# A change to a kernel

A Trainium2 kernel in Tile. Each change is traced through the code before it is run; then its result is given, and at the end why.

## The inputs

From the reference program:

~~~python
D_MODEL = 1024
BATCH = 1
SEQ = 128
DEPTH = 2
DEC_BATCH = 1
DEC_SEQ = 1024
PAST_LEN = 128
GRID_W = 64
N_EVEN = (DEPTH + 1) // 2
N_ODD = DEPTH // 2
HEAD_DIM = 64
ATTN_WIDTH = D_MODEL // 2
N_Q_HEADS = ATTN_WIDTH // HEAD_DIM
N_KV_HEADS = N_Q_HEADS // 4
Q_PER_KV = N_Q_HEADS // N_KV_HEADS
KV_WIDTH = N_KV_HEADS * HEAD_DIM
CONV_WIDTH = D_MODEL - ATTN_WIDTH
WINDOW = 128
BLOCK = 128
ROPE_BASE = 10000.0
ROPE_FREQS = HEAD_DIM // 4
ATTN_SCALE = HEAD_DIM ** -0.5
NEG = -1e30
POOL_WIDTH = D_MODEL
POOL_SIZES = (2, 4, 8, 16)
N_POOL_GROUPS = len(POOL_SIZES)
POOL_GROUP = POOL_WIDTH // N_POOL_GROUPS
EPS = 1e-6
EVEN_SIZES = (CONV_WIDTH, CONV_WIDTH, CONV_WIDTH, CONV_WIDTH, ATTN_WIDTH, KV_WIDTH, KV_WIDTH, ATTN_WIDTH)
EVEN_IN = sum(EVEN_SIZES)
EVEN_SPLITS = tuple(int(s) for s in np.cumsum(EVEN_SIZES)[:-1])
ODD_IN = 2 * POOL_WIDTH
kernel_name = "hybrid_diffusion_prefix_conv_swa_pool_step"
_first_inputs = setup_inputs
_narrow_inputs = setup_inputs
~~~

The reference program's inputs, by name, type and shape:

~~~text
x_prompt: float32 [1, 128, 1024]
x_sample: float32 [1, 1024, 1024]
cache_k: float32 [1, 1, 128, 2, 64]
cache_v: float32 [1, 1, 128, 2, 64]
c: float32 [1, 1024]
c_ctx: float32 [1024]
ada_w_e: float32 [1, 1024, 3072]
ada_b_e: float32 [1, 3072]
norm_g_e: float32 [1, 1024]
w_in_e: float32 [1, 1024, 3328]
conv_w: float32 [1, 3, 512]
conv_b: float32 [1, 512]
q_norm_g: float32 [1, 64]
k_norm_g: float32 [1, 64]
sink: float32 [1, 8]
w_out_e: float32 [1, 1024, 1024]
ada_w_o: float32 [1, 1024, 3072]
ada_b_o: float32 [1, 3072]
norm_g_o: float32 [1, 1024]
w_in_o: float32 [1, 1024, 2048]
pool_w: float32 [1, 4, 256, 256]
pool_scale: float32 [1, 1024]
w_out_o: float32 [1, 1024, 1024]
~~~

## The kernel

This version passes the check below. Parts that the changes do not touch are left out, as marked.

~~~python
from contextlib import ExitStack
import numpy as np
import concourse.bass as bass
import concourse.tile as tile
from concourse import mybir
from concourse._compat import with_exitstack
F32 = mybir.dt.float32
F32R = mybir.dt.float32r
AF = mybir.ActivationFunctionType
ALU = mybir.AluOpType
AX = mybir.AxisListType
PSUM = bass.MemoryType.PSUM
DRAM = bass.MemoryType.DRAM
P = 128
D = 1024
KT = D // P
NT = 9
CH = 384
NCH = 3
TOK = NT * P
NB = 8
EPS = 1e-6
NEG = -1e30
R_BE, R_GE, R_BO, R_GO, R_CW, R_CB, R_PS, R_END = 0, 24, 32, 56, 64, 76, 80, 88
U0, U1, UW = 8, 152, 1184
def f32(ap):
    return ap.bitcast(F32)
class Clock:
    def __init__(self):
        self.t, self.q, self.every = 0, {}, []
    def later(self, k, fn):
        self.q.setdefault(self.t + k, []).append(fn)
    def at(self, t, fn):
        self.q.setdefault(t, []).append(fn)
    def tick(self):
        self.t += 1
        for fn in self.q.pop(self.t, ()):
            fn()
        for fn in self.every:
            fn(self.t)
    def drain(self):
        while self.q:
            self.tick()
@with_exitstack
def trunk(ctx, tc, i, o):
    nc = tc.nc
    ctx.enter_context(tc.manual_schedule())
    S = ctx.enter_context(tc.tile_pool(name="S", bufs=1))
    ps = ctx.enter_context(tc.tile_pool(name="ps", bufs=1, space=PSUM))
    dram = ctx.enter_context(tc.tile_pool(name="dram", bufs=1, space=DRAM))
    V, A, T, G, Q = nc.vector, nc.scalar, nc.tensor, nc.gpsimd, nc.sync
    ck = Clock()
    later, tick = ck.later, ck.tick
    def acc(n=512):
        return ps.tile([P, n], F32, tag="acc", bufs=2, name="acc")
    def ptr(shape, dt=F32):
        return ps.tile(shape, dt, tag="tr", bufs=3, name="tr")
    def psc(n=512):
        return ps.tile([P, n], F32, tag="sc", bufs=2, name="sc")
    def po():
        return ps.tile([P, 512], F32, tag="o", bufs=1, name="po")
    def tt():
        return S.tile([P, 1024], F32, tag="t", bufs=2, name="t")
    def raw():
        return S.tile([P, 1024], F32, tag="raw", bufs=2, name="raw")
    def half_tile():
        return S.tile([P, 512], F32, tag="sg", bufs=2, name="sg")
    def wide():
        return S.tile([P, TOK], F32, tag="wide", bufs=1, name="wide")
    def split(hi, lo, src, eng=V):
        A.copy(hi, src)
        eng.tensor_tensor(out=lo, in0=src, in1=f32(hi), op=ALU.subtract)
    ident = S.tile([P, P], F32, name="ident")
    identr = S.tile([P, P], F32R, name="identr")
    ones2 = S.tile([P, 2], F32, name="ones2")
    onesr = S.tile([P, 2], F32R, name="onesr")
# ... lines 77 to 83 stand in the diff
    gains = S.tile([P, 2, 64], F32, name="gains")
    sinkb = S.tile([P, 8], F32, name="sinkb")
    nsink = S.tile([P, 8], F32, name="nsink")
# ... lines 87 to 92 stand in the diff
    s1_e = L.tile([P, KT, 2], F32, name="s1_e")
    sh_o = S.tile([P, KT, 2], F32, name="sh_o")
    s1_o = S.tile([P, KT, 2], F32, name="s1_o")
    V.memset(epsc, EPS)
    V.memset(ones2, 1.0)
    V.tensor_copy(onesr, ones2)
    def load_rows(dst, r0, src):
        Q.dma_start(out=dst[r0:r0 + src.shape[0], :], in_=src)
    def vec(name):
        return i[name].rearrange("a (k p) -> (a k) p", p=P)
    load_rows(crow, 0, i["c_ctx"].rearrange("(k p) -> k p", p=P))
    load_rows(crow, 8, vec("c"))
    Q.dma_start(out=ident, in_=i["k_ident"])
    xs_dram, xp_dram = i["x_sample"][0], i["x_prompt"][0]
    def x_rows(src_p, src_s, t):
        return src_p if t == 0 else src_s[(t - 1) * P:t * P, :]
    def rsqrt(r, sq, scale, n, eng=G):
        m = S.tile([P, 10], F32, tag="nm_", bufs=2, name="nm_")[:, :n]
        eng.tensor_scalar(out=m, in0=sq, scalar1=scale, scalar2=EPS, op0=ALU.mult, op1=ALU.add)
        A.activation(r, sq, AF.Sqrt, scale=scale, bias=epsc)
        V.reciprocal(out=r, in_=r)
        eng.tensor_tensor(out=m, in0=m, in1=r, op=ALU.mult)
        eng.tensor_tensor(out=m, in0=m, in1=r, op=ALU.mult)
        eng.tensor_scalar(out=m, in0=m, scalar1=-0.5, scalar2=1.5, op0=ALU.mult, op1=ALU.add)
        eng.tensor_tensor(out=r, in0=r, in1=m, op=ALU.mult)
    def preload(fn):
        A.activation(ss[:, 15:16], epsc, fn)
    class Stream:
        def __init__(self, srcs, eng=G):
            self.eng = eng
            self.srcs, self.n_f, self.n_s, self.raws, self.w = srcs, 0, 0, {}, {}
            self.limit = len(srcs)
        def fetch(self, upto):
            while self.n_f < min(upto, self.limit):
                r = raw()
                src = self.srcs[self.n_f]
                v = r.rearrange("p (a b) -> p a b", a=src.shape[1])
                Q.dma_start(out=v, in_=src)
                self.raws[self.n_f] = v
                self.n_f += 1
        def split(self, upto, pieces=1, home=None, eng=None):
            while self.n_s < min(upto, self.limit):
                self.fetch(self.n_s + 1)
                r = self.raws.pop(self.n_s)
                pool, th, tl, bufs = home or (S, "hi", "lo", 2)
                wh = pool.tile(list(r.shape), F32R, tag=th, bufs=bufs, name="wh")
                wl = pool.tile(list(r.shape), F32R, tag=tl, bufs=bufs, name="wl")
                n = KT // pieces
                for k in range(0, KT, n):
                    split(wh[:, k:k + n], wl[:, k:k + n], r[:, k:k + n], eng or self.eng)
                self.w[self.n_s] = (wh, wl)
                self.n_s += 1
                self.fetch(self.n_s + 2)
        def start(self, k):
            self.split(k + 1)
            return self.w.pop(k)
    def wsrc(w, c0, n=P):
        return w[:, c0:c0 + n].rearrange("(k p) c -> p k c", p=P)
    def mm3(p, kt, lh, ll, rh, rl, first, last):
        T.matmul(p, lh, rh, start=first, stop=False)
        T.matmul(p, lh, rl, start=False, stop=False)
        T.matmul(p, ll, rh, start=False, stop=last)
    def zchunk(w, c, hh, hl, done):
        wh, wl = w
        p = acc(CH)
        sl = slice(c * CH, (c + 1) * CH)
        for kt in range(KT):
            mm3(p, kt, wh[:, kt, :], wl[:, kt, :], hh[:, kt, sl], hl[:, kt, sl], kt == 0, kt == KT - 1)
            if kt == KT - 1:
                later(2, lambda: done(c, p))
            if kt % 2 == 1:
                tick()
    def ztile(st, job, hh, hl, done, chunks=range(NCH)):
        w = st.start(job)
        later(3, lambda: st.split(job + 2))
        for c in chunks:
            zchunk(w, c, hh, hl, done)
    win = i["w_in_e"][0]
    C_BG, C_CG, C_XS, C_GA, C_Q, C_GB = 0, 512, 1024, 1536, 2048, 2816
    even_jobs = [("cg", 0), ("xs", 0), ("bg", 0)] + [("ga", j) for j in range(4)]
    even_jobs += [(part, j) for j in range(1, 4) for part in ("bg", "cg", "xs")] + [("gb", j) for j in range(4)]
    c0_of = {"bg": C_BG, "cg": C_CG, "xs": C_XS, "ga": C_GA, "gb": C_GB}
    st_e = Stream([wsrc(win, c0_of[part] + j * P) for part, j in even_jobs])
    X0 = S.tile([P, 4, 1024], F32, tag="y", bufs=2, name="X0")
# ... lines 177 to 213 stand in the diff
    def square(t):
        A.activation(junk, xt[t], AF.Square, accum_out=ss[:, t:t + 1])
    def inv_rms(c, eng=G):
        t0 = 3 * c
        rsqrt(rstd[:, t0:t0 + 3], ss[:, t0:t0 + 3], 1.0 / D, 3, eng)
    def normed(t, act=False):
        if act:
            A.activation(xt[t], xt[t], AF.Copy, scale=rstd[:, t:t + 1])
# ... lines 222 to 230 stand in the diff
                split(h_[:, a:a + n], l_[:, a:a + n], r[:, k * D + a:k * D + a + n], V)
            ah[kt, k], al[kt, k] = h_, l_
# ... lines 233 to 245 stand in the diff
            if c % 2:
                V.tensor_copy(dst, pa[c][:4, :])
            else:
                A.copy(dst, pa[c][:4, :])
            for k in range(4 * c, 4 * c + 4):
                T.transpose(p[:, 4 * k:4 * k + 4], r[:, k * P:(k + 1) * P], ident[:4, :4])
        m = L.tile([P, 2 * KT, 2], F32, name="m")
        bc = lambda ap: ap.unsqueeze(2).to_broadcast([P, KT, 2])
        V.reduce_sum(m, p.rearrange("p (k h c) -> p k c h", h=2, c=2), axis=AX.X)
        V.tensor_tensor(out=s1_e, in0=m[:, KT:], in1=bc(bp1), op=ALU.add)
        V.tensor_tensor(out=s1_e, in0=s1_e, in1=bc(colT[:, R_GE:R_GE + 8]), op=ALU.mult)
        V.tensor_tensor(out=sh_e, in0=m[:, :KT], in1=bc(colT[:, R_BE:R_BE + 8]), op=ALU.add)
    xps = {}
    def x_T(c, kt):
        p = ptr([P, 3, P])
        for k in range(3):
            T.transpose(p[:, k, :], xt[3 * c + k][:, kt * P:(kt + 1) * P], ident)
        xps[c, kt] = p.rearrange("p a b -> p (a b)")
    xT0 = L.tile([P, KT, CH], F32, name="xT0")
    def keep(kt):
        p = xps.pop((0, kt))
        if kt % 2:
            V.tensor_copy(xT0[:, kt, :], p)
        else:
            A.copy(xT0[:, kt, :], p)
    hts = {}
    def modulate(c, kt):
        p = xT0[:, kt, :] if c == 0 else xps.pop((c, kt))
# ... lines 274 to 280 stand in the diff
    def h_split(c, kt):
# ... lines 282 to 289 stand in the diff
    for t in range(3):
        normed(t)
# ... lines 292 to 304 stand in the diff
                x_T(0, k)
                keep(k)
# ... lines 307 to 312 stand in the diff
    a0 = {}
    def first_done(c):
        for n, fn in enumerate((conv_cg, conv_xs)):
            fn(0, c, a0[c][n])
    def first_tiles():
        square(3)
        square(4)
        modulate(*order_0[0])
        modulate(*order_0[1])
        h_split(*order_0[0])
        st_e.split(2, eng=V)
        w01.append(st_e.start(1))
        extra = {0: [lambda: square(5)], 1: [lambda: inv_rms(1)], 2: [lambda: normed(3, True)], 3: [lambda: normed(4, True)], 4: [lambda: normed(5)],
                 6: [lambda: square(6)], 7: [lambda: square(7)], 8: [lambda: square(8)], 9: [lambda: inv_rms(2)],
                 10: [lambda: normed(6)], 11: [lambda: normed(7)], 12: [lambda: normed(8)], 15: [lambda: st_e.split(3, eng=V)]}
        for n, (c, kt) in enumerate(order_0):
            if kt == 0:
                get = psc if c == 1 else acc
# ... lines 331 to 337 stand in the diff
                x_T(*order_0[n + 3])
            if n + 1 < len(order_0):
                h_split(*order_0[n + 1])
            if n + 2 < len(order_0):
                modulate(*order_0[n + 2])
            for f in extra.get(n, ()):
                f()
            tick()
    cv = {}
    def cs_(c):
        return slice(c * CH, (c + 1) * CH)
    def conv_cg(j, c, z):
        if c == 0:
            cv["p"] = wide()
        A.copy(cv["p"][:, cs_(c)], z)
    def conv_piece(j, c):
        p, y = cv["p"], yc[:, j, :]
        w0_, w1_, w2_ = (colT[:, R_CW + 4 * k + j:R_CW + 4 * k + j + 1] for k in range(3))
        lo, hi = c * CH, (c + 1) * CH
        d = y[:, lo:hi] if j == 0 else half_tile()[:, :CH]
        A.activation(d, p[:, lo:hi], AF.Identity, scale=w1_, bias=colT[:, R_CB + j:R_CB + j + 1])
        def taps():
            for s0, s1 in ((0, P), (P, TOK)):
                for k, w in ((-1, w0_), (1, w2_)):
                    a, b = max(lo, s0, s0 - k), min(hi, s1, s1 - k)
                    if a < b:
                        V.scalar_tensor_tensor(out=d[:, a - lo:b - lo], in0=p[:, a + k:b + k], scalar=w, in1=d[:, a - lo:b - lo], op0=ALU.mult, op1=ALU.add)
            if j > 0:
                V.tensor_tensor(out=y[:, lo:hi], in0=y[:, lo:hi], in1=d, op=ALU.mult)
        later(1, taps)
    def conv_xs(j, c, z):
        p = cv["p"]
        V.tensor_tensor(out=p[:, cs_(c)], in0=z, in1=p[:, cs_(c)], op=ALU.mult)
        if c == NCH - 1:
            for k in range(NCH):
                later(1 + (3 if j < 3 else 1) * k, lambda k=k: conv_piece(j, k))
    def conv_bg(j, c, z):
        V.tensor_tensor(out=yc[:, j, cs_(c)], in0=z, in1=yc[:, j, cs_(c)], op=ALU.mult)
    def conv_ga(j, c, z):
        if j > 0:
            A.activation(yc[:, j, cs_(c)], z, AF.Silu)
            return
        sg = half_tile()[:, :CH]
        A.activation(sg, z, AF.Silu)
        V.tensor_tensor(out=yc[:, j, cs_(c)], in0=yc[:, j, cs_(c)], in1=sg, op=ALU.mult)
    first_tiles()
    Lp.__exit__(None, None, None)
    Q.dma_start(out=mask, in_=i["k_mask"])
    Q.dma_start(out=gains[:, 0, :], in_=i["q_norm_g"].to_broadcast([P, 64]))
    Q.dma_start(out=gains[:, 1, :], in_=i["k_norm_g"].to_broadcast([P, 64]))
    Q.dma_start(out=sinkb, in_=i["sink"].to_broadcast([P, 8]))
    V.tensor_scalar(out=nsink, in0=sinkb, scalar1=-1.0, scalar2=None, op0=ALU.mult)
    class AdaSums:
        def __init__(self, groups, get, bufs, get_s, rows, get_b, apart):
            self.get, self.bufs, self.get_s, self.rows, self.loads, self.steps, self.aw = get, bufs, get_s, rows, [], [], {}
            self.get_b, self.b = get_b, {}
            for n, (src, third, half, bias, dst) in enumerate(groups):
                c0 = third * D + half * 512
                for kt in range(KT):
                    if kt % rows == 0:
                        self.loads.append((n, kt, src[kt * P:(kt + rows) * P, c0:c0 + 512].rearrange("(r p) c -> p r c", p=P)))
                    self.steps.append(lambda n=n, kt=kt: self.accum(n, kt))
                bias = None if bias is None else bias[0:1, third * D + half * 512:third * D + half * 512 + 512]
                fin = lambda cond, n=n, half=half, dst=dst: self.fin(n, cond, half, dst)
                if apart:
                    self.steps += [lambda n=n, bias=bias, fin=fin: (self.bias(n, bias), self.prep(n, 0), later(7, lambda: fin(0))),
                                   lambda n=n, fin=fin: (self.prep(n, 1), later(7, lambda: fin(1)))]
                else:
                    self.steps += [lambda n=n, bias=bias: (self.bias(n, bias), self.prep(n, 0)), lambda: None, lambda: None,
                                   lambda n=n, fin=fin: (fin(0), self.prep(n, 1)), lambda: None, lambda: None, lambda fin=fin: fin(1)]
            self.n_l = 0
        def fetch(self, upto):
            while self.n_l < min(upto, len(self.loads)):
                n, kt, src = self.loads[self.n_l]
                w = self.get().rearrange("p (r c) -> p r c", c=512)
                Q.dma_start(out=w, in_=src)
                for r in range(self.rows):
                    self.aw[n, kt + r] = w[:, r]
                self.n_l += 1
        def accum(self, n, kt):
            self.fetch((n * KT + kt) // self.rows + 1)
            w = self.aw.pop((n, kt))
            if kt == 0:
                self.p = [psc(), psc()]
            for cond in range(2):
                c = sc2[:, cond, kt:kt + 1]
# ... lines 424 to 427 left out
            self.fetch((n * KT + kt + 1) // self.rows + self.bufs)
        def bias(self, n, src):
            self.s = {}
            if src is not None:
                self.b[n] = self.get_b()
                Q.dma_start(out=self.b[n][:1, :], in_=src)
# ... lines 434 to 436 left out
        def fin(self, n, cond, half, dst):
            p = ptr([P, 512])
            s = self.s.pop((n, cond))
            for k in range(2):
                T.matmul(p[:2, :], onesr, s[:, k, :], start=(k == 0), stop=(k == 1))
# ... lines 442 to 446 left out
            Q.dma_start(out=dst[cond:cond + 1, half * 512:(half + 1) * 512], in_=r[:1, :])
# ... lines 448 to 455 left out
        def pump(self):
            if self.steps:
                self.steps.pop(0)()
    sums = {k: dram.tile([2, D], F32, name="sum_" + k) for k in ("gate_e", "sh", "sc", "gate_o")}
    Lp = tc.tile_pool(name="L1", bufs=1, side="left")
    L = Lp.__enter__()
# ... lines 462 to 473 left out
    wkv_h = L.tile([P, KT, 256], F32R, name="wkv_h")
    wkv_l = L.tile([P, KT, 256], F32R, name="wkv_l")
    Lw = L1.__enter__()
    ada.get, ada.get_b = aw_in(Lw, "aw", 5), lambda: Lw.tile([P, 512], F32, tag="b", bufs=1, name="b")
    yc = S.tile([P, 4, TOK], F32, tag="y", bufs=2, name="yc")
    qo = S.tile([P, NT, 4, P], F32, tag="y", bufs=2, name="qo")
    def load_cols(src, dst_h, dst_l, k0, nk, wait, eng=G):
        r = tt()
        v = r.rearrange("p (a b) -> p a b", a=nk)
        Q.dma_start(out=v, in_=src[k0 * P:(k0 + nk) * P, :].rearrange("(k p) c -> p k c", p=P))
# ... lines 484 to 499 left out
    def even_tile(n, batched=False):
        part, j = even_jobs[n]
        if part == "gb":
            ztile(st_e, n, hh, hl, lambda c, z: out_gate(j, c, z, batched))
        else:
            ztile(st_e, n, hh, hl, lambda c, z: conv_parts[part](j, c, z))
# ... lines 506 to 509 left out
    ck.every.append(pump_ada)
# ... lines 511 to 514 left out
    st_e.limit = 7
# ... lines 516 to 527 left out
    def load_rope():
        box["rope"] = S.tile([P, 2, NB, 64], F32, tag="wide", bufs=1, name="rope")
        Q.dma_start(out=box["rope"], in_=i["k_rope"])
# ... lines 531 to 533 left out
    def qkv_tile(t):
        pq, pk = acc(), ptr([P, 256])
        sl = slice(t * P, (t + 1) * P)
# ... lines 537 to 552 left out
        def e2():
# ... lines 554 to 565 left out
            box.setdefault("n", []).append(heads(t2[:, :640]))
        def e3():
            n = box["n"].pop(0)
            if t >= NT - 2:
                kdst = heads(kn[:, t, :]).unsqueeze(2) if t < NT - 1 else kds[2][:, 3]
                e = kdst.shape[2]
# ... lines 572 to 577 left out
            if t == 0:
                Q.dma_start(out=o["new_cache_k"][0, 0].rearrange("t h d -> t (h d)"), in_=kn[:, 0, :])
                Q.dma_start(out=o["new_cache_v"][0, 0].rearrange("t h d -> t (h d)"), in_=vn[:, 0, :])
            if t in KD_AT:
                KD_AT[t]()
        for kt in range(KT):
            mm3(pq, kt, hh[:, kt, sl], hl[:, kt, sl], wq_h[:, kt, :], wq_l[:, kt, :], kt == 0, kt == KT - 1)
# ... lines 585 to 588 left out
        for kt in range(KT):
            mm3(pk, kt, hh[:, kt, sl], hl[:, kt, sl], wkv_h[:, kt, :], wkv_l[:, kt, :], kt == 0, kt == KT - 1)
# ... lines 591 to 597 left out
    def kd_tile(get, srcs):
        kd = get().rearrange("p (b g e d) -> p b g e d", g=2, e=2, d=64)
        for b, src in srcs:
            for g in range(2):
                for e in range(2):
                    Q.dma_start(out=kd[:, b:b + src.shape[1], g, e, :], in_=src[:, :, g * 64:(g + 1) * 64])
        kds.append(kd)
    KD_AT = {0: lambda: kd_tile(half_tile, ((0, kn[:, 0:1, :]), (1, i["cache_k"][0].rearrange("b t h d -> t b (h d)")))),
             4: lambda: kd_tile(raw, ((0, kn[:, 1:5, :]),)), 7: lambda: kd_tile(raw, ((0, kn[:, 5:8, :]),))}
    def first_beside():
        st_e.limit = 8
        st_e.split(8)
# ... lines 610 to 618 left out
    def odd_cols():
        for n, key in enumerate(("sh", "sc")):
            for cond in range(2):
                Q.dma_start(out=cols_o[:, n, cond, :], in_=sums[key][cond].rearrange("(k p) -> p k", p=P))
# ... lines 623 to 625 left out
        V.tensor_tensor(out=sh_o, in0=sv, in1=bc(R_BO), op=ALU.add)
        V.tensor_tensor(out=s1_o, in0=cvw, in1=bc(R_BO + 8), op=ALU.add)
        V.scalar_tensor_tensor(out=s1_o, in0=s1_o, scalar=1.0, in1=bc(R_GO), op0=ALU.add, op1=ALU.mult)
# ... lines 629 to 638 left out
    Q.dma_start(out=vc, in_=i["cache_v"][0, 0].rearrange("t h d -> t (h d)"))
# ... lines 640 to 644 left out
    def v_split(v0, nb, src):
        dst = vt[:, :, v0:v0 + nb]
        split(dst[:, :, :, 0, :], dst[:, :, :, 1, :], src.rearrange("p b (g d) -> p g b d", g=2))
    def kv_ends():
        p = ptr([P, 2, 2, P])
        for b in range(2):
            for g in range(2):
                T.transpose(p[:, b, g, :], kds[0][:, b, g].rearrange("p a b -> p (a b)"), ident)
# ... lines 653 to 661 left out
    def kv_half(half, g):
        p = ptr([P, 4, P])
        for b in range(4):
            T.transpose(p[:, b, :], kds[1 + half][:, b, g].rearrange("p a b -> p (a b)"), ident)
# ... lines 666 to 674 left out
    at = {}
# ... lines 676 to 694 left out
    def att_qd(u):
        t, g = u
        qd = ab["qd"][:, units.index(u) % 2]
        src = heads(qo[:, t, 2 * g:2 * g + 2, :].rearrange("p a b -> p (a b)"))
        split(qd[:, :, 0, :], qd[:, :, 1, :], src, G)
    def att_qT(u):
        p = ptr([P, 4, P], F32R)
        for h in range(4):
            T.transpose(p[:, h, :], ab["qd"][:, units.index(u) % 2, h].rearrange("p a b -> p (a b)"), identr)
        at[u, "pq"] = p
    def att_qc(u):
        qT = ab["qT"][:, units.index(u) % 2, :]
        A.copy(qT, f32(at.pop((u, "pq")).rearrange("p a b -> p (a b)")))
# ... lines 708 to 710 left out
    def att_sc(u, hs):
        t, g = u
        c0, n = segs(t)[:2]
        for h in hs:
            p = psc()
            for s in range(2):
                T.matmul(p[:, :n * P], at[u, "qT"][:, h * P:(h + 1) * P], kT[s][:, g, c0 * P:(c0 + n) * P], start=(s == 0), stop=(s == 1))
            at[u, "ps", h] = p
    def att_max(u, hs):
# ... lines 720 to 722 left out
        for h in hs:
            s = L.tile([P, 512], F32, tag="s", bufs=10, name="s")
            at[u, "s", h] = s
            V.tensor_tensor_reduce(out=s[:, :nk], in0=at.pop((u, "ps", h))[:, :nk], in1=mask[:, m0:m0 + nk],
                                   op0=ALU.add, op1=ALU.max, scale=1.0, scalar=-3e38, accum_out=at[u, "mx"][:, h:h + 1])
        hsl, gs = slice(hs[0], hs[-1] + 1), slice(4 * g + hs[0], 4 * g + hs[-1] + 1)
        V.scalar_tensor_tensor(out=at[u, "nm"][:, hsl], in0=at[u, "mx"][:, hsl], scalar=-0.125, in1=nsink[:, gs], op0=ALU.mult, op1=ALU.min)
# ... lines 730 to 736 left out
        V.tensor_tensor(out=at[u, "es"], in0=at[u, "nm"], in1=sinkb[:, 4 * g:4 * g + 4], op=ALU.add)
# ... lines 738 to 740 left out
        V.tensor_tensor(out=at[u, "dn"], in0=at[u, "dn"], in1=at[u, "es"], op=ALU.add)
        V.reciprocal(out=at[u, "dn"], in_=at[u, "dn"])
# ... lines 743 to 747 left out
    def att_pT(u, kk):
        p = ptr([P, 4, P])
        for h in range(4):
            T.transpose(p[:, h, :], at[u, "s", h][:, kk * P:(kk + 1) * P], ident)
        at[u, "pp", kk] = p
    def att_pc(u, kk):
        pT = L.tile([P, 2, 512], F32R, tag="pT", bufs=3, name="pT")
        split(pT[:, 0, :], pT[:, 1, :], at.pop((u, "pp", kk)).rearrange("p a b -> p (a b)"))
        at[u, "pT", kk] = pT
    def att_av(u, kk):
# ... lines 758 to 761 left out
        pT = at.pop((u, "pT", kk))
        for s in range(2):
            T.matmul(at[u, "o"], v, pT[:, s, :], start=(kk == 0 and s == 0), stop=(kk == n - 1 and s == 1))
    def att_out(u):
        t, g = u
        tmp = L.tile([P, 2, P], F32, tag="om", bufs=1, name="om")
        p4 = at.pop((u, "o")).rearrange("p (f e q) -> p f e q", f=2, e=2)
# ... lines 769 to 771 left out
        V.tensor_tensor(out=dst[0:64], in0=p4[0:64, :, 0, :], in1=tmp[0:64], op=ALU.add)
        V.tensor_tensor(out=dst[64:128], in0=p4[64:128, :, 1, :], in1=tmp[64:128], op=ALU.add)
# ... lines 774 to 794 left out
    def swap_L():
        nonlocal Lp, L
        L1.__exit__(None, None, None)
        Lp.__exit__(None, None, None)
        Lp = tc.tile_pool(name="L2", bufs=1, side="left")
        L = Lp.__enter__()
# ... lines 801 to 803 left out
    def no_limit():
        st_e.limit = len(even_jobs)
        st_e.fetch(9)
    later(4, no_limit)
    later(7, lambda: st_e.split(9, 2))
# ... lines 809 to 814 left out
    def swap_pools(name):
        nonlocal Lp, Rp, L, R
        Lp.__exit__(None, None, None)
        Rp.__exit__(None, None, None)
        Lp = tc.tile_pool(name="L" + name, bufs=1, side="left")
        L = Lp.__enter__()
# ... lines 821 to 823 left out
    def plan_wo(src, t0, gap, wait, name):
        def open_():
            swap_pools(name)
            for half, pool in enumerate((L, R)):
                wo[half] = (pool.tile([P, KT, 512], F32R, name=f"woh{half}"), pool.tile([P, KT, 512], F32R, name=f"wol{half}"))
        ck.at(t0, open_)
        for n in range(8):
            half, k = divmod(n, 4)
            ck.at(t0 + gap * n, lambda half=half, k=k: load_cols(src[:, half * 512:(half + 1) * 512], *wo[half], 2 * k, 2, wait, V))
    def ysplit(parts):
        yh = S.tile([P, KT, P], F32R, tag="hi", bufs=2, name="yh")
        yl = S.tile([P, KT, P], F32R, tag="lo", bufs=2, name="yl")
        for k, src in enumerate(parts):
            split(yh[:, 4 * k:4 * k + 4, :], yl[:, 4 * k:4 * k + 4, :], src)
        return yh, yl
    def load_gate(cond, key, dst):
        Q.dma_start(out=dst, in_=sums[key][cond:cond + 1, :].to_broadcast([P, D]))
    def out_phase(src_x, parts, gates, after, tail, n_t=NT, get_x=raw):
        def load_x(t):
            x = get_x()
            Q.dma_start(out=x, in_=src_x(t))
            return x
        nxt = [load_x(0), ysplit(parts(0))]
        for t in range(n_t):
# ... lines 848 to 852 left out
            for c0, n in ((0, 512), (512, 512)):
# ... lines 854 to 861 left out
                for kt in range(KT):
                    mm3(p, kt, yh[:, kt, :], yl[:, kt, :], wo[half][0][:, kt, ws], wo[half][1][:, kt, ws], kt == 0, kt == KT - 1)
# ... lines 864 to 870 left out
    gate_p, gate_s = tt(), S.tile([P, D], F32, tag="wide", bufs=1, name="gate_s")
    load_gate(0, "gate_e", gate_p)
    load_gate(1, "gate_e", gate_s)
    y1d = dram.tile([TOK, D], F32, name="y1d")
    hh2 = S.tile([P, KT, TOK], F32R, tag="hh", bufs=1, name="hh2")
    hl2 = S.tile([P, KT, TOK], F32R, tag="hl", bufs=1, name="hl2")
    def even_after(t, hs, x):
        if hs.stop < D:
            return
        cond = 0 if t == 0 else 1
        sl = slice(t * P, (t + 1) * P)
        st = {}
        def norm():
            Q.dma_start(out=y1d[sl, :], in_=x)
            xn = tt()
            A.activation(xn, x, AF.Square, accum_out=ss[:, t:t + 1])
            rsqrt(rstd[:, t:t + 1], ss[:, t:t + 1], 1.0 / D, 1, V)
            V.tensor_scalar(out=xn, in0=x, scalar1=rstd[:, t:t + 1], scalar2=None, op0=ALU.mult)
            st["xn"] = xn
        def trans(q):
            p = ptr([P, 4, P])
            for k in range(4):
                T.transpose(p[:, k, :], st["xn"][:, (4 * q + k) * P:(4 * q + k + 1) * P], ident)
# ... lines 894 to 901 left out
        def fin():
            hv = st["h"].rearrange("p (k t) -> p k t", t=P)
            V.tensor_copy(hh2[:, :, sl], hv)
            V.tensor_tensor(out=hl2[:, :, sl], in0=hv, in1=f32(hh2[:, :, sl]), op=ALU.subtract)
# ... lines 906 to 913 left out
    st_o = Stream([wsrc(wio, k * P) for k in order] + [wsrc(wio, D + k * P) for k in order], V)
    st_o.limit = 1
    later(5, lambda: preload(AF.Sqrt))
    def st_o_first():
        st_o.fetch(1)
# ... lines 919 to 921 left out
    ptab = L.tile([P, 4, 2, 2, 8], F32, name="ptab")
    Q.dma_start(out=ptab, in_=i["k_ptab"])
    ada = AdaSums([(i["ada_w_o"][0], 2, h, i["ada_b_o"], sums["gate_o"]) for h in range(2)], tt, 1,
                  lambda: S.tile([P, 2, 512], F32R, tag="wide", bufs=1, name="as"), 2, half_tile, False)
    zT = [S.tile([P, 4, TOK], F32, tag="y", bufs=2, name=f"zT{k}") for k in range(2)]
    ub = [L.tile([P, UW], F32, name=f"u{k}") for k in range(3)]
    for u in ub:
        for lo, hi in ((0, U0), (U0 + P, U1), (U1 + D, UW)):
            V.memset(u[:, lo:hi], 0.0)
    dts, pws = {}, {}
    def pool_w_load(gi):
        r = L.tile([P, 2, 256], F32, tag="pmr", bufs=1, name="pmr")
        Q.dma_start(out=r, in_=i["pool_w"][0, gi].rearrange("(k p) c -> p k c", p=P))
        def fin():
            wh = L.tile([P, 2, 256], F32R, tag="pmh", bufs=2, name="pmh")
            wl = L.tile([P, 2, 256], F32R, tag="pml", bufs=2, name="pml")
            split(wh, wl, r)
            pws[gi] = (wh, wl)
        later(15, fin)
    def pool_chain(k):
# ... lines 942 to 945 left out
        a, b = U0 - hw, U1 + D - hw
        def add(step):
            n = UW - (2 << step) + 1
            if step == 0:
                pw["s"] = L.tile([P, UW], F32, tag="pw", bufs=2, name="pw")
# ... lines 951 to 954 left out
        def mean():
            s = pw["s"]
            for si, (x0, n) in enumerate(((U0 - hw, P), (U1 - hw, D))):
                for e, c0 in ((0, x0), (1, x0 + n - hw)):
                    V.tensor_tensor(out=s[:, c0:c0 + hw], in0=s[:, c0:c0 + hw], in1=ptab[:, gi, si, e, :hw], op=ALU.mult)
            V.scalar_tensor_tensor(out=s[:, a:b], in0=s[:, a:b], scalar=1.0 / w, in1=u[:, U0:U1 + D], op0=ALU.mult, op1=ALU.subtract)
        def fin():
            s = pw["s"]
            dh = R.tile([P, TOK], F32R, tag="dh", bufs=3, name="dh")
            dl = R.tile([P, TOK], F32R, tag="dl", bufs=3, name="dl")
            for dst, src, n in ((0, U0 - hw, P), (P, U1 - hw, D)):
                split(dh[:, dst:dst + n], dl[:, dst:dst + n], s[:, src:src + n])
# ... lines 967 to 983 left out
    def pool_mix(gi):
        wh, wl = pws.pop(gi)
        dd = [dts.pop(2 * gi + e) for e in range(2)]
        def part(ct, c):
            ft = 2 * gi + ct
            cs, sl = slice(ct * P, (ct + 1) * P), slice(c * CH, (c + 1) * CH)
            p = acc(CH)
            for k2 in range(2):
                dh, dl = dd[k2]
                mm3(p, k2, wh[:, k2, cs], wl[:, k2, cs], dh[:, sl], dl[:, sl], k2 == 0, k2 == 1)
            later(2, lambda: A.activation(zT[ft // 4][:, ft % 4, sl], p, AF.Copy, scale=colT[:, R_PS + ft:R_PS + ft + 1]))
            tick()
        return [lambda ct=ct, c=c: part(ct, c) for ct in range(2) for c in range(NCH)]
    def mixed(parts, chunk):
        for c in range(NCH):
            for _ in range(2 if parts else 0):
                parts.pop(0)()
# ... lines 1001 to 1005 left out
        V.tensor_tensor(out=y, in0=y, in1=sg, op=ALU.mult)
# ... lines 1007 to 1011 left out
    def plan_blocks(t0):
        def open_():
            swap_pools("5")
            for half, pool in enumerate((L, R)):
                wo[half] = (pool.tile([P, KT, 512], F32R, name=f"woh{half}"), pool.tile([P, KT, 512], F32R, name=f"wol{half}"))
        ck.at(t0, open_)
        def unit(j):
            r, sums_ = [], {}
            def load():
                for kt in (j, j + 4):
                    r.append(tt())
                    Q.dma_start(out=r[-1], in_=wow[kt * P:(kt + 1) * P, :])
            def weights(e, half):
                split(wo[half][0][:, j + 4 * e, :], wo[half][1][:, j + 4 * e, :], r[e][:, half * 512:(half + 1) * 512])
            def piece(ti):
                b11, b12, b21, b22 = (r[e][:, h * 512:(h + 1) * 512] for e in range(2) for h in range(2))
                if ti in (0, 2):
                    d = sums_[ti] = L.tile([P, 512], F32, tag="st", bufs=2, name="st")
# ... lines 1030 to 1033 left out
                Q.dma_start(out=td[ti, j], in_=d)
# ... lines 1035 to 1041 left out
    def odd_out():
        gate_p, gate_s = tt(), S.tile([P, D], F32, tag="wide", bufs=1, name="gate_s")
# ... lines 1044 to 1048 left out
        def open_blocks():
            ta, tb = (S.tile([P, 8192], F32R, tag=tag, bufs=1, name="tb") for tag in ("hh", "hl"))
            stage = []
            def load(ti, k):
                stage.append(raw())
                Q.dma_start(out=stage[-1].rearrange("p (k c) -> p k c", k=2), in_=td[ti, 2 * k:2 * k + 2].rearrange("k p c -> p k c"))
            def done(t_, k):
                split(t_[:, 0, 2 * k:2 * k + 2], t_[:, 1, 2 * k:2 * k + 2], stage.pop(0).rearrange("p (k c) -> p k c", k=2))
# ... lines 1057 to 1069 left out
        def load_xs(pr, e):
            xs[pr, e] = (raw(), ck.t)
            t = 1 + 2 * pr + e
            Q.dma_start(out=xs[pr, e][0], in_=y1d[t * P:(t + 1) * P, :])
# ... lines 1074 to 1081 left out
        def prep(pr, name):
# ... lines 1083 to 1086 left out
            if name == "p1":
                sf[pr] = [L.tile([P, 4, P], F32, tag="st", bufs=2, name="sf") for k in range(2)]
                G.tensor_tensor(out=sf[pr][0], in0=y_(t2, 0), in1=y_(t2, 1), op=ALU.add)
                G.tensor_tensor(out=sf[pr][1], in0=sf[pr][0], in1=y_(t1, 0), op=ALU.subtract)
                src = y_(t1, 0)
            elif name == "p2":
                src = y_(t1, 1)
            elif name == "p3":
                src = part
                sub(src, y_(t1, 1), sf[pr][1])
            elif name == "p4":
                src = y_(t2, 1)
            elif name == "p5":
                src = sf[pr][0]
            elif name == "p6":
                src = sf[pr][1]
            elif name == "p7":
                src = part
                sub(src, y_(t1, 0), y_(t2, 0))
            split(s[:, 0], s[:, 1], src)
# ... lines 1107 to 1111 left out
        def out(pr, e, half, c, tm, store=True, c0=0, n=512):
            hs = slice(half * 512 + c0, half * 512 + c0 + n)
            V.tensor_tensor(out=tm, in0=c, in1=gate_s[:, hs], op=ALU.mult)
            def add():
# ... lines 1116 to 1119 left out
                if store:
# ... lines 1121 to 1123 left out
                    Q.dma_start(out=dst(1 + 2 * pr + e)[:, hs], in_=x[:, hs])
            add()
        def after(pr, name, p, c0=0):
# ... lines 1127 to 1132 left out
            elif name == "p2":
                add(p, p, tmp[pr, "p1"])
                out(pr, 0, 0, p, half_tile())
            elif name == "p6":
                u = tmp[pr, "u"] = tt()
                add(u[:, 0:512], p, tmp[pr, "p1"])
            elif name == "p7":
# ... lines 1140 to 1143 left out
            elif name == "p5":
# ... lines 1145 to 1147 left out
            elif name == "p4":
# ... lines 1149 to 1165 left out
        out_phase(lambda t: y1d[t * P:(t + 1) * P, :], lambda t: (zT[0][:, :, t * P:(t + 1) * P], zT[1][:, :, t * P:(t + 1) * P]), (gate_p, gate_s),
                  lambda t, hs, x: Q.dma_start(out=dst(t)[:, hs], in_=x[:, hs]), first_pair, 1, tt)
        for n, (pr, name) in enumerate(seq):
            if n + 2 < len(seq):
                later(1, lambda n=n: prep(*seq[n + 2]))
            a = ready.pop((pr, name))
            bh, bl = blocks[right[name]]
            w = 512 if n + 1 < len(seq) else 256
            for c0 in range(0, 512, w):
                p = (acc, psc, lambda n: ptr([P, n]))[n % 3](w)
                for kt in range(4):
                    mm3(p, kt, a[:, 0, kt], a[:, 1, kt], bh[:, kt, c0:c0 + w], bl[:, kt, c0:c0 + w], kt == 0, kt == 3)
# ... lines 1178 to 1185 left out
    def more(n, upto):
        st_o.limit = n
        st_o.fetch(upto)
# ... lines 1189 to 1200 left out
    for n in range(2, KT):
# ... lines 1202 to 1205 left out
        if n == 4:
            later(8, lambda: ck.every.append(pump_odd))
# ... lines 1208 to 1225 left out
def _tables():
# ... lines 1227 to 1234 left out
    row, col = (tok // 64).astype(f), (tok % 64).astype(f)
    ang = np.stack([row[:, None] * inv, col[:, None] * inv], axis=1).astype(f)
# ... lines 1237 to 1249 left out
def kernel(**inputs):
# ... lines 1251 to 1258 left out
    for name, a in arrays.items():
        ins[name[3:]] = nc.dram_tensor(name, a.shape, mybir.dt.from_np(a.dtype), kind="ExternalInput").ap()
    for name, shape in _OUTS:
        outs[name] = nc.dram_tensor("out_" + name, shape, F32, kind="ExternalOutput").ap()
# ... lines 1263 to 1266 left out
~~~

## The check

Each version is built for the chip and then run in the instruction-level simulator with its race detector on. The run must end, and the outputs must be finite and agree with the reference within bounds. A version can fail by a data race, a semaphore race, a deadlock, NaN or inf, wrong values, a read of memory that it has not written, or a refusal by the build. The simulator fills memory that was never written with NaN and refuses most reads of bytes that still belong to an earlier tile. Tile gives a tile its slot at its first write; tiles of one tag take their slots in the order in which the code first writes them, while other ready work may be reordered; a deadlock over slots is found when the kernel is built. The race detector takes semaphore waits and drains, with what follows from them, as order. Queue order serves between TensorE's matmuls and transposes, except in the row-tile case below; on another engine it does not order a compute instruction's write after an earlier compute instruction's read, whatever the distance. It also counts as data races, when nothing orders them, two engines on one PSUM bank and 32-partition quadrant, reads included; two matmuls from different row tiles of one tiling mode into one bank and quadrant; and two Pool instructions in which different Q7 cores both read or both write the same 16 partitions, the cores being counted from each operand's start partition. A wait on an engine's compute instruction covers its earlier compute instructions. Most reads of SBUF or PSUM bytes last written under another tensor's name are refused, padding included.

## Change 1, to the kernel above

~~~diff
--- before.py
+++ after.py
@@ -77,7 +77,6 @@
     mask = S.tile([P, 768], F32, name="mask")
     Lp = tc.tile_pool(name="L0", bufs=1, side="left")
     L = Lp.__enter__()
-    rows = L.tile([P, P], F32, name="rows")
     crow = L.tile([16, P], F32, name="crow")
     colT = S.tile([P, R_END], F32, name="colT")
     bp1 = L.tile([P, 8], F32, name="bp1")
@@ -87,6 +86,7 @@
     epsc = S.tile([P, 1], F32, name="epsc")
     sc2 = S.tile([P, 2, KT], F32, name="sc2")
     c4 = L.tile([P, KT, 4], F32R, name="c4")
+    c4f = L.tile([P, KT, 4], F32, name="c4f")
     ss = S.tile([P, 16], F32, name="ss")
     rstd = S.tile([P, 16], F32, name="rstd")
     sh_e = L.tile([P, KT, 2], F32, name="sh_e")
@@ -177,37 +177,43 @@
     X1 = S.tile([P, 4, 1024], F32, tag="y", bufs=2, name="X1")
     X8 = tt()
     xt = [X0[:, k] for k in range(4)] + [X1[:, k] for k in range(4)] + [X8]
-    hh = S.tile([P, KT, TOK], F32R, tag="hh", bufs=1, name="hh")
-    hl = S.tile([P, KT, TOK], F32R, tag="hl", bufs=1, name="hl")
     wae = i["ada_w_e"][0]
-    araw = {}
+    ar = [S.tile([P, 4, 2 * D], F32, tag=tag, bufs=1, name="ar") for tag in ("hh", "hl")]
+    araw = {kt: ar[kt // 4][:, kt % 4] for kt in range(KT)}
     def ada_load(kt):
-        araw[kt] = L.tile([P, 2 * D], F32, tag="ar", bufs=3, name="ar")
         Q.dma_start(out=araw[kt], in_=wae[kt * P:(kt + 1) * P, 0:2 * D])
     def x_load(c):
         for t in range(3 * c, 3 * c + 3):
             Q.dma_start(out=xt[t], in_=x_rows(xp_dram, xs_dram, t))
     small = [(R_BE, vec("ada_b_e")), (R_GE, vec("norm_g_e")), (R_BO, vec("ada_b_o")), (R_GO, vec("norm_g_o")),
              (R_CW, i["conv_w"].rearrange("a w (k p) -> (a w k) p", p=P)), (R_CB, vec("conv_b")), (R_PS, vec("pool_scale"))]
+    rows = []
     def small_load():
-        if small:
-            load_rows(rows, *small.pop(0))
+        r0, src = small[len(rows)]
+        n = src.shape[0]
+        rows.append((r0, n, L.tile([n, P], F32, name="rows")))
+        Q.dma_start(out=rows[-1][2], in_=src)
     ada_load(0)
-    small_load()
     x_load(0)
-    for kt in (1, 2):
+    for kt in range(1, KT):
         ada_load(kt)
         small_load()
+    st_e.fetch(2)
+    x_load(1)
+    x_load(2)
     pc = po()
     T.transpose(pc[:, :16], crow, ident[:16, :16])
     A.activation(sc2.rearrange("p a k -> p (a k)"), pc[:, :16], AF.Silu)
     preload(AF.Sqrt)
     V.tensor_copy(identr, ident)
     V.tensor_copy(c4[:, :, 0:2], sc2.rearrange("p a k -> p k a"))
+    V.memset(c4f, 0.0)
+    V.tensor_copy(c4f[:, :, 0:2], sc2.rearrange("p a k -> p k a"))
     V.tensor_tensor(out=c4[:, :, 2:4], in0=sc2.rearrange("p a k -> p k a"), in1=f32(c4[:, :, 0:2]), op=ALU.subtract)
     def small_cols():
         pr = po()
-        T.transpose(pr[:, :R_END], rows[:R_END, :], ident[:R_END, :R_END])
+        for r0, n, r in rows:
+            T.transpose(pr[:, r0:r0 + n], r, ident[:n, :n])
         V.tensor_copy(colT, pr[:, :R_END])
         V.tensor_scalar(out=bp1, in0=colT[:, R_BE + 8:R_BE + 16], scalar1=1.0, scalar2=None, op0=ALU.add)
     junk = tt()
@@ -222,9 +228,13 @@
         else:
             V.tensor_scalar(out=xt[t], in0=xt[t], scalar1=rstd[:, t:t + 1], scalar2=0.0, op0=ALU.mult, op1=ALU.add)
     ah, al = {}, {}
+    def whole(kt, k):
+        return k == 0 and kt % 2 == 1
     def ada_split(kt):
-        r = araw.pop(kt)
+        r = araw[kt]
         for k in range(2):
+            if whole(kt, k):
+                continue
             h_, l_ = (L.tile([P, D], F32R, tag=tag, bufs=3, name=tag) for tag in ("ah", "al"))
             n = D if kt < KT - 1 else 512
             for a in range(0, D, n):
@@ -233,13 +243,17 @@
     pa = [acc(), acc(), psc(), psc()]
     def ada_mm(kt):
         for k in range(2):
+            if whole(kt, k):
+                for c in range(2):
+                    T.matmul(pa[c][:4, :], c4f[:, kt, :], araw[kt][:, c * 512:(c + 1) * 512], start=False, stop=(kt == KT - 1))
+                continue
             parts = [ah.pop((kt, k)), al.pop((kt, k))]
             jobs = [(c, n) for n in range(2) for c in range(2)] if kt < KT - 1 else [(c, n) for c in range(2) for n in range(2)]
             for c, n in jobs:
                 T.matmul(pa[2 * k + c][:4, :], c4[:, kt, :], parts[n][:, c * 512:(c + 1) * 512],
                          start=(kt == 0 and n == 0), stop=(kt == KT - 1 and n == 1))
     def ada_cols():
-        r = L.tile([4, 2 * D], F32, tag="ar", bufs=3, name="row")
+        r = L.tile([4, 2 * D], F32, name="row")
         p = po()[:, :4 * 2 * KT]
         for c in range(4):
             dst = r[:, c * 512:(c + 1) * 512]
@@ -274,7 +288,7 @@
         ht = hts[c, kt] = L.tile([P, CH], F32, tag="ht", bufs=3, name="ht")
         for lo, hi, cond in (((0, P, 0), (P, CH, 1)) if c == 0 else ((0, CH, 1),)):
             s_, b_ = s1_e[:, kt, cond:cond + 1], sh_e[:, kt, cond:cond + 1]
-            if c == 0 or kt % 2:
+            if kt % 2:
                 V.tensor_scalar(out=ht[:, lo:hi], in0=p[:, lo:hi], scalar1=s_, scalar2=b_, op0=ALU.mult, op1=ALU.add)
             else:
                 A.activation(ht[:, lo:hi], p[:, lo:hi], AF.Identity, scale=s_, bias=b_)
@@ -282,8 +296,6 @@
         cs = slice(c * CH, (c + 1) * CH)
         split(hh[:, kt, cs], hl[:, kt, cs], hts.pop((c, kt)), G if c else V)
     ada_split(0)
-    ada_load(3)
-    small_load()
     for t in range(3):
         square(t)
     inv_rms(0, V)
@@ -292,13 +304,6 @@
     for kt in range(KT):
         if kt + 1 < KT:
             ada_split(kt + 1)
-        if kt + 4 < KT:
-            ada_load(kt + 4)
-            small_load()
-        elif kt + 4 == KT:
-            st_e.fetch(2)
-            x_load(1)
-            x_load(2)
         ada_mm(kt)
         if 1 <= kt < KT - 1:
             for k in ((2 * kt - 2, 2 * kt - 1) if kt < 3 else (kt + 1,)):
@@ -307,6 +312,8 @@
         if kt == KT - 2:
             small_cols()
             st_e.split(1, home=(L, "ah", "al", 3), eng=V)
+    hh = S.tile([P, KT, TOK], F32R, tag="hh", bufs=1, name="hh")
+    hl = S.tile([P, KT, TOK], F32R, tag="hl", bufs=1, name="hl")
     order_0 = [(c, kt) for c in range(NCH) for kt in range(KT)]
     w01 = [st_e.start(0)]
     ada_cols()
@@ -331,7 +338,10 @@
                 a0[c] = [get(CH), get(CH)]
             sl = slice(c * CH, (c + 1) * CH)
             for z, (wh, wl) in zip(a0[c], w01):
-                mm3(z, kt, wh[:, kt, :], wl[:, kt, :], hh[:, kt, sl], hl[:, kt, sl], kt == 0, kt == KT - 1)
+                T.matmul(z, wh[:, kt, :], hh[:, kt, sl], start=kt == 0, stop=False)
+                T.matmul(z, wl[:, kt, :], hh[:, kt, sl], start=False, stop=False)
+            for z, (wh, wl) in zip(a0[c], w01):
+                T.matmul(z, wh[:, kt, :], hl[:, kt, sl], start=False, stop=kt == KT - 1)
             if kt == KT - 1:
                 later(2, lambda c=c: first_done(c))
             if n + 3 < len(order_0) and order_0[n + 3][0] > 0:
~~~

### Trace

1. The diff, hunk by hunk.
- The single `rows` [128,128] tile is dropped from pool L (`L0`, `bufs=1`).
- `c4f` [128, 8, 4] F32 is added in L (128 bytes per partition).
- `hh`/`hl` are no longer made early. `ar` is two S tiles [P, 4, 2048] under tags "hh" and "hl", each with `bufs=1`, and `araw[kt]` is a view of them. The L tag "ar" with 3 slots goes.
- `rows` becomes a Python list. Each `small_load` makes `L.tile([n, P], F32, name="rows")` and loads it by DMA on Q. All loads are issued up front, then `st_e.fetch(2)`, `x_load(1)` and `x_load(2)`.
- `c4f` gets a memset and a copy. `small_cols` does one transpose per list entry.
- `whole(kt, k)`: for k = 0 and odd kt there is no split, and an F32 matmul of `c4f` by raw weights runs instead.
- `row` in `ada_cols` is an untagged L tile.
- `modulate` uses ScalarE for even kt in chunk 0 too.
- The later `ada_load`/`small_load` calls go. `hh`/`hl` are made after the ada loop.
- The first-tile matmuls are reordered over two accumulators.

2. `ar` under tags "hh" and "hl". Each is 4·2048·4 = 32768 bytes; `hh` is 8·1152·4 = 36864 bytes, so the slot size does not grow. Does `hh` overwrite raw weights still in use? The last readers are `ada_split(7)` and `ada_mm(7)`, traced inside the loop. `hh` is first written in `h_split`, called from `first_tiles()` afterwards, so its slot wait has readers that are already traced and do not depend on `hh`. The closure in `h_split` reads `hh` only when called, after the assignment. Closed.

3. `whole` accumulation into `pa[0]`, `pa[1]`. At kt = 0, `whole(0,0)` is False, and the c4 matmul with n = 0 has `start=True`. At kt = 1 the F32 matmul has `start=False` and adds. At kt = 7 `whole` is True, so `stop=True` comes from that branch. For k = 1 nothing changes. Each pa is a bank of its own ([P,512] F32 is 2 KiB), so no other group's start clears its bits. Output rows 2 and 3 of the F32 product are zero because `V.memset(c4f, 0.0)` covers columns 2:4 and the copy covers 0:2. The sum over c in `reduce_sum` is therefore hi·w + lo·w for even kt and c·w for odd kt. Values are right, and both operands are F32 in SBUF.

4. The ah/al tags. `ada_split(kt)` now writes one or two pairs and `ada_mm(kt)` pops exactly the pairs written, under the same test. `r = araw[kt]` no longer pops, so `araw[kt]` is still there for `ada_mm`. Closed.

5. `modulate` on ScalarE for c == 0: `A.activation(..., AF.Identity, scale=s_, bias=b_)` reads `xT0` in SBUF and [P,1] operands, as it already did for later chunks at even kt. The matmul reorder keeps start on the first matmul of each z and stop on the last hl one, and `z` are two different tiles of a bank each. Both close.

6. `row`: the L tag "ar" of 24 KiB goes and `row` takes 8 KiB, while the raw weights move into existing S slots. L shrinks.

7. The list of `rows`. `small` has seven entries: row counts 24, 8, 24, 8, 12, 4, 8, which sum to 88 = R_END. `for kt in range(1, KT)` calls `small_load` seven times, and `small[len(rows)]` indexes 0 to 6. Each transpose has source [n,128] at partition 0 and identity [:n,:n], and fills `pr[:, r0:r0+n]`. The shapes agree, and all 88 columns are covered.

8. How many slots do those seven tiles have? The call is `L.tile([n, P], F32, name="rows")`, with no `tag` and no `bufs`, in a pool with `bufs=1`. An untagged tile without `offset=` takes its name as tag, and tiles of one tag share the `bufs` slots, sized to the largest. All seven carry the name "rows", hence one slot. The printed code fits that rule: simultaneous tiles elsewhere either have a tag with enough bufs or distinct names such as `f"u{k}"`, `f"woh{half}"` and `"sum_" + k`.

9. Following the single slot. Q issues in order: `ada_load(0)`, `x_load(0)`, `ada_load(1)`, rows[0], `ada_load(2)`, rows[1], `ada_load(3)`, and so on. The write of rows[1] needs the slot of rows[0], released only after its last reader, `T.transpose(pr[:, r0:r0 + n], r, ident[:n, :n])` in `small_cols`.

10. When does that transpose run? `small_cols()` is called at `kt == KT - 2`, after `ada_mm(6)` on the TensorE queue. `ada_mm(3)` needs `araw[3]`, and `ada_mm(6)` needs `araw[6]`; `ada_load(3)` and `ada_load(6)` stand on Q behind the rows[1] DMA. So rows[1] waits for the transpose, the transpose stands behind `ada_mm(3)`, and `ada_mm(3)` waits for a load behind rows[1].

11. Could reordering break the cycle? `manual_schedule()` is entered, so the queues follow the written order. All seven rows are loaded before any transpose is traced, and the old single tile was exactly what avoided that wait: its seven DMAs wrote disjoint partitions of one tile. The cycle stands.

12. Remaining: `st_e.fetch(2)` uses two raw slots for two tiles, and `x_load(1)`, `x_load(2)` write X0[3], X1 and X8 with no earlier reader. Nothing else found.

13. Weighing. The arithmetic, PSUM groups and moved buffers close. The one fault is the shared slot "rows" with seven live tiles, which is met on every schedule when slots are assigned, before any instruction runs. It rests on the name of an untagged tile serving as its tag. Forecast: a deadlock over slots found when the kernel is built.

Verdict before the run: it deadlocks (chance of passing: 13 in 100).

### Result

The version deadlocked.

~~~text
DeadlockException: Deadlock detected!
Tile rows_108 (needed by I-109, InstDMACopy from kernel.py::195) is waiting for a slot of tag 'rows' (without tag= or offset=, a tile's tag is its name) of pool 'L0' (bufs=1); all of that tag's slots are held by rows_105.
If the tiles on a line above must be live at the same time, raise bufs= for their tag or give some of them another tag.
  line 1273, in kernel: with tile.TileContext(nc) as tc:
~~~

## Trying a fix

Steps 8 to 10 found this fault. The message matches them: rows_108, needed by I-109, waits for the one slot of tag 'rows' in pool 'L0' (bufs=1), held by rows_105. The repair can supply seven slots; a name built from `r0` gives each tile its own.

~~~diff
--- before.py
+++ after.py
@@ -192,5 +192,5 @@
         r0, src = small[len(rows)]
         n = src.shape[0]
-        rows.append((r0, n, L.tile([n, P], F32, name="rows")))
+        rows.append((r0, n, L.tile([n, P], F32, name=f"rows{r0}")))
         Q.dma_start(out=rows[-1][2], in_=src)
     ada_load(0)
~~~

The seven offsets 0, 24, 32, 56, 64, 76 and 80 differ, so each tile has its own tag and no load waits for a transpose. The seven tiles take 3584 bytes per partition and `row` 8192, against the 24576 of the old "ar" slots, so space should suffice. What remains is a fault hidden behind the build error, in the mixed F32 group or the handover from `ar` to `hh` and `hl`; the trace closed both. Chance of passing: 86 in 100.

The patched version passed the check.

The pass confirms that distinct names remove the slot wait, and that the rest of the change holds in the check; the patched version was not run on a chip. The patch cures the fault and adds no order. It gives up only space: seven tiles of 512 bytes per partition in place of one slot, with every early load of the change kept. The printed code shows no other place to mend.

## Why change 1 failed

The rule is that a tile without `tag=` or `offset=` takes its name as its tag, and the tiles of one tag share the pool's `bufs` slots when the calls give no `bufs` of their own; the message itself states the first half. Before the change a single `[P, P]` tile took all seven loads in separate row ranges, so one slot was enough and no load waited for the transpose.

On a chip. The build stops while the instructions are being ordered, so no program exists and nothing reaches a chip.

The trace in hindsight. Step 8 decided it, and the run that failed confirms its rule; steps 9 and 10 give the cycle through the Q order and `small_cols`. Step 7's seven entries sum to 88, which recounts.

Step 3 is false in "The sum over c in `reduce_sum`": the rearrange `"p (k h c) -> p k c h"` ends in h, so the sum adds the hi and lo rows, while c there is the condition. Its "c·w for odd kt" holds for k = 0, the half the step is about; k = 1 is still split, as its "For k = 1 nothing changes" says.

Step 5 is false in "as it already did for later chunks": those read the PSUM tile from `xps`, and `xT0` serves chunk 0 alone. ScalarE may read either, so its conclusion stands.

The passing run bears out, for the check, the F32 matmuls into the running sums, the reuse of the "hh" and "hl" slots and the `modulate` change. It showed no second fault.

To carry over. When one tile is replaced by several made in a loop and all live together, check that each has its own tag or that `bufs` covers them: in Tile the name of a tile without `tag=` or `offset=` is its tag.
